# A change to a kernel

A Trainium2 kernel in raw Bass. Each change is traced through the code before it is run; then its result is given, and at the end why.

## The inputs

From the reference program:

~~~python
D_MODEL = 1024
BATCH = 1
SEQ = 512
DEPTH = 2
CTX_LEN = 256
GRID_W = 64
HEAD_DIM = 64
N_GROUPS = 4
GROUP_HEADS = D_MODEL // (N_GROUPS * HEAD_DIM)
GW = GROUP_HEADS * HEAD_DIM
D_MIX = N_GROUPS * GW
DIFF_HALF = HEAD_DIM // 2
Q_BLOCK = 128
ROPE_BASE = 10000.0
DECAY_LORA = 64
ICLR_LORA = 64
GATE_LORA = 128
RWKV_GN_EPS = 64e-5
RWKV_COLS = 3 * GW + 2 * DECAY_LORA + 2 * ICLR_LORA + GATE_LORA
GDN_CONV = 3
GDN_CHUNK = 64
GDN_COLS = 4 * GW + 4 * GROUP_HEADS
WIN_H = 8
WIN_W = 16
ATTN_COLS = 3 * GW
IN_COLS = ATTN_COLS + RWKV_COLS + GDN_COLS + ATTN_COLS
PEER_HEADS = 8
PEER_KEYS = 128
PEER_EXPERTS = PEER_KEYS * PEER_KEYS
PEER_QDIM = 256
PEER_HALF = PEER_QDIM // 2
PEER_TOPK = 16
PEER_BLOCK = 128
DN_ALPHA = (2 * DEPTH) ** 0.25
DN_BETA = (8 * DEPTH) ** -0.25
LN_EPS = 1e-5
kernel_name = 'hybrid_diffusion_parallel_groups_peer'
F32 = jnp.float32
~~~

The reference program's inputs, by name, type and shape:

~~~text
x: float32 [1, 512, 1024]
c: float32 [1, 1024]
ctx: float32 [1, 256, 1024]
c_ctx: float32 [1024]
w_ada: float32 [2, 1024, 6144]
b_ada: float32 [2, 6144]
w_in: float32 [2, 1024, 3728]
w_out: float32 [2, 1024, 1024]
ln_mix_g: float32 [2, 1024]
ln_mix_b: float32 [2, 1024]
ln_ffn_g: float32 [2, 1024]
ln_ffn_b: float32 [2, 1024]
diff_lam: float32 [2, 4, 32]
diff_norm_g: float32 [2, 64]
rwkv_mu: float32 [2, 2, 1152]
rwkv_w0: float32 [2, 2, 256]
rwkv_w2: float32 [2, 2, 64, 256]
rwkv_a0: float32 [2, 2, 256]
rwkv_a2: float32 [2, 2, 64, 256]
rwkv_g2: float32 [2, 128, 256]
rwkv_kk: float32 [2, 256]
rwkv_ka: float32 [2, 256]
rwkv_rk: float32 [2, 4, 64]
rwkv_ln_g: float32 [2, 256]
rwkv_ln_b: float32 [2, 256]
gdn_conv: float32 [2, 3, 768]
gdn_a_log: float32 [2, 2, 4]
gdn_dt_bias: float32 [2, 2, 4]
gdn_norm_g: float32 [2, 64]
nat_rpb: float32 [2, 4, 15, 31]
peer_wq: float32 [2, 1024, 2048]
peer_keys: float32 [2, 8, 2, 128, 128]
peer_u: float32 [2, 16384, 1024]
peer_v: float32 [2, 16384, 1024]
~~~

## The kernel

This version passes the check below. Parts that the changes do not touch are left out, as marked.

~~~python
from contextlib import ExitStack, contextmanager
import numpy as np
import concourse.bass as bass
import concourse.mybir as mybir
F32 = mybir.dt.float32
U32 = mybir.dt.uint32
ALU = mybir.AluOpType
ACT = mybir.ActivationFunctionType
X = mybir.AxisListType.X
P = 128
D = 1024
SEQ = 512
CTX = 256
TOK = CTX + SEQ
TILES = TOK // P
CTX_TILES = CTX // P
DEPTH = 2
# ... lines 18 to 36 left out
C = 64
# ... lines 38 to 43 left out
ALPHA = (2 * DEPTH) ** 0.25
# ... lines 45 to 67 left out
    for part, pos in ((0, t // GRID_W), (1, t % GRID_W)):
# ... lines 69 to 92 left out
def stage(nc, *names, pool_dmas=False):
    with ExitStack() as es:
        sems = [es.enter_context(nc.semaphore(n)) for n in names]
# ... lines 96 to 112 left out
def sbuf(nc, l, name, shape, dt=F32):
    return nc.sbuf_tensor(f"{name}{l}", shape, dt)
# ... lines 115 to 118 left out
    def link(ins):
        count[0] += 1
        ins.then_inc(sem, 1)
        eng.wait_ge(sem, count[0])
        return ins
# ... lines 124 to 126 left out
def over_rows(row, *shape):
    return row.unsqueeze(0).to_broadcast([P] + list(row.shape))
def ln_first(v, link, x, stats, mv, var_ready):
    for k in range(2):
        link(v.bn_stats(stats[:, k, :], x[:, k * 512:(k + 1) * 512]))
    link(v.bn_aggr(mv[:, 0:2], stats[:, :, :].rearrange("p a b -> p (a b)")))
    v.tensor_scalar(mv[:, 2:3], mv[:, 1:2], LN_EPS, None, ALU.add).then_inc(var_ready, 1)
def ln_last(v, link, out, x, mv, std_ready, n):
    v.wait_ge(std_ready, n)
    link(v.reciprocal(mv[:, 4:5], mv[:, 3:4]))
    link(v.tensor_scalar(out, x, mv[:, 0:1], mv[:, 4:5], ALU.subtract, ALU.mult))
# ... lines 138 to 142 left out
def kind_of(i):
    return 1 if i < CTX_TILES else 0
# ... lines 145 to 206 left out
        sb = lambda n, sh: es.enter_context(sbuf(nc, l, n, sh))
# ... lines 208 to 214 left out
        sb = lambda n, sh: es.enter_context(sbuf(nc, l, "qk_" + n, sh))
# ... lines 216 to 287 left out
def attend_stage(nc, l, t, s, b, consts):
    tiles = list(range(CTX_TILES, TILES)) + (list(range(CTX_TILES)) if l + 1 < DEPTH else [])
    pairs = [(i, h) for i in tiles for h in range(HEADS)]
    NX, NT = len(pairs), len(tiles)
# ... lines 292 to 298 left out
        sb = lambda n, sh: es.enter_context(sbuf(nc, l, "at_" + n, sh))
# ... lines 300 to 590 left out
    first, end = col, col + wide
# ... lines 592 to 601 left out
    for tiles in ((0, 1), (2, 3), (4, 5)):
# ... lines 603 to 611 left out
def inflow_stage(nc, l, t, s, consts):
# ... lines 613 to 625 left out
    with ExitStack() as es:
        sb = lambda n, sh: es.enter_context(sbuf(nc, l, "pp_" + n, sh))
# ... lines 628 to 630 left out
        stats, mv = [sb(f"stats{u}", [P, 2, 6]) for u in range(2)], [sb(f"mv{u}", [P, 8]) for u in range(2)]
# ... lines 632 to 656 left out
        with stage(nc, *names, pool_dmas=True) as (block, *sems):
# ... lines 658 to 662 left out
            h_in, w_in, gone = (h0_in, h1_in), (w0_in, w1_in), (gone0, gone1, gone2)
# ... lines 664 to 669 left out
            def _(sp):
                wv = t["w_in"][l].rearrange("(k p) n -> p k n", p=P)
                def load_h(i):
                    if i >= 2:
                        sp.wait_ge(ring_done, norm_job[(i - 2, 1)] + 1)
                    sp.dma_start(h[i % 2][:], s["h"][i]).then_inc(h_in[i % 2], 16)
# ... lines 676 to 705 left out
                loads = [(mu[:, 0], over_rows(t["rwkv_mu"][l, 0])), (mu[:, 2], over_rows(t["rwkv_mu"][l, 1])), (g2[:], t["rwkv_g2"][l]),
# ... lines 707 to 817 left out
            def _(act):
# ... lines 819 to 857 left out
                def sigmoids(i):
# ... lines 859 to 869 left out
                    act.activation(n8[:, 2, :], n8[:, 1, :], ACT.Sqrt).then_inc(groot_ready, 1)
# ... lines 871 to 906 left out
            def _(v):
                link = chained(v, dve_step)
                def norm(i):
                    hh, m = h[i % 2], mv[i % 2]
                    v.wait_ge(h_in[i % 2], 16 * (i // 2 + 1))
# ... lines 912 to 914 left out
                def prepare(i):
# ... lines 916 to 985 left out
                    for d in range(2):
# ... lines 987 to 989 left out
                        last = v.tensor_tensor(quantity(out, d, 3), heads_of(e_in[:, d]), heads_of(r), ALU.mult)
# ... lines 991 to 1001 left out
                    for d in range(2):
                        hs = slice(d * HEADS, (d + 1) * HEADS)
                        for n, (src, by) in enumerate(((gk, bg), (gk, beta), (gk, None), (gq, None), (gq, egc), (gk, egap), (gval, beta))):
                            if by is None:
                                last = v.tensor_copy(quantity(gout, d, n), heads_of(src))
                            else:
                                last = v.tensor_tensor(quantity(gout, d, n), heads_of(src), heads_bc(by[:, hs]), ALU.mult)
# ... lines 1009 to 1030 left out
def load_scans(eng, s, i, dst, landed):
    for k in range(2):
        for d in range(2):
            src = s["scan"][k, d].rearrange("c t g -> (c t) g")[i * P + (0 if d == 0 else 8 * C):i * P + (0 if d == 0 else 8 * C) + P, :]
            eng.dma_start(dst[:, k, d], src).then_inc(landed, 16)
# ... lines 1036 to 1040 left out
def scan_stats(v, link, x, sq, q, part, var_ready):
# ... lines 1042 to 1051 left out
    else:
        link(v.tensor_scalar(q[:, 2, 0:HEADS], q[:, 1, 0:HEADS], 1.0 / HD, GN_EPS, ALU.mult, ALU.add))
        v.tensor_scalar(q[:, 2, HEADS:], q[:, 1, HEADS:], 1.0 / HD, NORM_EPS, ALU.mult, ALU.add).then_inc(var_ready, 1)
def scan_scaled(v, link, x, q, part, lg, lb, gg, rp, gp, y, y_ready):
# ... lines 1056 to 1065 left out
    else:
        link(v.tensor_tensor(y[:, GW:2 * GW], yb, rp[:, 1], ALU.mult))
        v.tensor_tensor(y[:, 2 * GW:3 * GW], yc, gp[:], ALU.mult).then_inc(y_ready, 1)
def chunk_stage(nc, l, t, s, wq, lent, consts):
    first = mix_tiles(l)[0]
# ... lines 1071 to 1074 left out
    with ExitStack() as es:
        sb = lambda n, sh: es.enter_context(sbuf(nc, l, "ch_" + n, sh))
# ... lines 1077 to 1110 left out
        with stage(nc, *names, *[f"nat_in{u}" for u in range(SLOTS_IN)]) as (block, *sems):
            (masks_in, zeroed, diag_ready, dg_done, raw_ready, du_ready, dd_ready, ddm_ready, t_done, t_copied, at_done, at0_ready, at1_ready,
             g_done, g_kept, m_ready, begun0, begun1, flip0_done, flip1_done, xt0_ready, xt1_ready, xy0_done, xy1_done, xy0_ready, xy1_ready,
             z0_done, z1_done, rhs_done, rhs0_ready, rhs1_ready, n_done, nn0_ready, nn1_ready, ds_done, st0_ready, st1_ready,
             o_done, o_ready, dec_ready, dve_step, stored0, stored1, wq_in, y0_in, po_var, po_root, y0_ready, *nat_in) = sems
            begun, flip_done, xt_ready, xy_done, xy_ready, z_done = (begun0, begun1), (flip0_done, flip1_done), (xt0_ready, xt1_ready), (xy0_done, xy1_done), (xy0_ready, xy1_ready), (z0_done, z1_done)
            rhs_ready, nn_ready, st_ready, stored = (rhs0_ready, rhs1_ready), (nn0_ready, nn1_ready), (st0_ready, st1_ready), (stored0, stored1)
# ... lines 1118 to 1121 left out
            def store_output(eng, c, k, b):
                n, back = kept.index(c), 11 - c if c < CTX_CHUNKS else 23 - c
                for d, place in ((0, c), (1, back)):
                    eng.dma_start(s["scan"][k, d, place].rearrange("t (a b e) -> b t a e", a=2, b=2)[b],
                                  half(oo[n % 2], b)[:, k, 2 * d:2 * d + 2]).then_inc(stored[n % 2], 16)
            def chunk_used(eng, c):
                eng.wait_ge(ds_done, 2 * c + 2)
                if c in kept:
                    eng.wait_ge(o_done, kept.index(c) + 1)
            @block.sync
            def _(sp):
# ... lines 1133 to 1145 left out
                def store(c):
                    if c not in kept:
                        return
                    sp.wait_ge(o_ready, kept.index(c) + 1)
# ... lines 1150 to 1159 left out
                def load_first():
# ... lines 1161 to 1167 left out
                    for u in range(2):
                        sp.wait_ge(stored[u], 16 * 8 * len([c for n, c in enumerate(kept) if c <= last and n % 2 == u]))
                    load_scans(sp, s, first, first_row["ys"], y0_in)
                    load_factors(sp, s, first, first_row["rp"], first_row["gp"], first_row["y"], y0_in)
                    for dst, src in (("lg", "rwkv_ln_g"), ("lb", "rwkv_ln_b"), ("gg", "gdn_norm_g")):
                        sp.dma_start(first_row[dst], over_rows(t[src][l])).then_inc(y0_in, 16)
# ... lines 1174 to 1182 left out
                sp.wait_ge(y0_in, 16 * 11)
                for u in range(2):
                    sp.wait_ge(stored[u], 16 * 8 * (len(kept) // 2))
# ... lines 1186 to 1199 left out
            def _(pe):
# ... lines 1201 to 1230 left out
                def differences(c):
                    pe.wait_ge(diag_ready, c + 1)
# ... lines 1233 to 1353 left out
            def _(act):
                def keep_turned(c, g):
# ... lines 1356 to 1358 left out
                    act.activation(tp[g][c % 3][:], ps[:, A_BANKS[(0, 2, 0, 2, 1)[g]], 0:len(PAIRS[g])], ACT.Copy).then_inc(t_copied, 1)
                def keep_xy(c, lev):
                    for k in range(2):
                        act.wait_ge(xy_done[k], STEPS * c + lev)
                        act.activation(my[k][:], ps[:, B_BANK[k], 0], ACT.Copy).then_inc(xy_ready[k], 1)
# ... lines 1364 to 1372 left out
                def keep_right(c):
                    act.wait_ge(rhs_done, 2 * c + 1)
                    act.activation(rhs[0][:], ps[:, S_BANK[0], 0], ACT.Copy).then_inc(rhs_ready[0], 1)
                def keep_solution(c):
                    act.wait_ge(n_done, 2 * c + 1)
                    act.activation(nn[0][:], ps[:, S_BANK[0], 0], ACT.Copy, scale=-1.0).then_inc(nn_ready[0], 1)
                def keep_outputs(c):
                    if c in kept:
                        n = kept.index(c)
                        if n >= 2:
                            act.wait_ge(stored[n % 2], 16 * 8 * (n // 2))
                        act.wait_ge(o_done, n + 1)
                        act.activation(oo[n % 2][:], ps[:, O_BANK], ACT.Copy).then_inc(o_ready, 1)
                for d in range(2):
                    load_natural(act, 0, 1, d)
                for it in range(CHUNKS + 2):
# ... lines 1389 to 1415 left out
                    if it == CHUNKS:
                        act.wait_ge(po_var, 1)
                        act.activation(first_row["rr"][:, 3, :], first_row["rr"][:, 2, :], ACT.Sqrt).then_inc(po_root, 1)
# ... lines 1419 to 1422 left out
            def _(v):
# ... lines 1424 to 1426 left out
                def diagonal(c):
# ... lines 1428 to 1430 left out
                    v.tensor_tensor(diag[:], eye_s, gc(c), ALU.mult).then_inc(diag_ready, 1)
# ... lines 1432 to 1499 left out
                def first_stats(part):
                    if part == 0:
                        v.wait_ge(y0_in, 16 * 11)
                    scan_stats(v, link, first_row["ys"], first_row["sq"], first_row["rr"], part, po_var)
                def first_scaled(part):
                    if part == 0:
                        v.wait_ge(po_root, 1)
# ... lines 1507 to 1551 left out
                        begin(a)
                    if B:
                        join(b, 5)
                first_scaled(2)
def post_norm_first(v, link, z, y, gate, stats, mv, var_ready):
# ... lines 1557 to 1568 stand in the diff
        z = [sb(f"z{u}", [P, D]) for u in range(2)]
        y, ys, rp, gp, rr = [[first_row[n], sb(f"{n}1", sh)] for n, sh in
                             (("y", [P, D]), ("ys", [P, 2, 2, GW]), ("rp", [P, 2, GW]), ("gp", [P, GW]), ("rr", [P, 6, 2 * HEADS]))]
        lg, lb, gg, sq = [first_row[n] for n in ("lg", "lb", "gg", "sq")]
        yT = [sb("yT", [P, KT, P])[:], b["tb"][1][:].rearrange("p (k n) -> p k n", k=KT)]
        stats, mv = sb("stats", [P, 2, 6]), sb("mv", [P, 8])
# ... lines 1575 to 1588 stand in the diff
                    if j >= 2:
                        if j > 2:
                            sp.wait_ge(y_ready, j - 2)
                        sp.wait_ge(turn_done, 2 * (j - 1))
                    load_scans(sp, s, tiles[j], ys[j % 2], y_in[j % 2])
# ... lines 1594 to 1611 stand in the diff
                load_y(1)
                for k in range(1, 4):
                    load_w(k)
                load_h(0)
                for dst, src in ((g[:], over_rows(t["ln_mix_g"][l])), (bb[:], over_rows(t["ln_mix_b"][l]))):
                    sp.dma_start(dst, src).then_inc(keys_in, 16)
                sp.dma_start(b["mod"][:], over_rows(s["mods"][l][kind_of(tiles[0]), 3 * D:5 * D]).rearrange("p (a n) -> p a n", a=2)).then_inc(r["q"]["mod_in"], 16)
                for dst, src in ((b["keys"][:], t["keys"][l]), (b["iota"][:], t["k_iota"])):
                    sp.dma_start(dst, src).then_inc(keys_in, 16)
                load_h(1)
                load_y(2)
# ... lines 1623 to 1634 stand in the diff
                    if j:
                        pe.wait_ge(y_ready, j)
                        pe.wait_ge(yT_ready, 2 * j)
                    if j == 2:
                        pe.wait_ge(r["q"]["q_ready"], 2)
                        pe.wait_ge(r["q"]["s_ready"], 2)
                    for h in range(2):
                        for k in range(4):
                            kk = 4 * h + k
                            tr = pe.transpose(ps[:, 4 + h, k * P:(k + 1) * P], y[j % 2][:, kk * P:(kk + 1) * P], consts["ident"][:])
# ... lines 1645 to 1652 stand in the diff
                        for h in range(2):
                            mm = pe.matmul(ps[:, mix_bank(j) + h, :], yT[j % 2][:, k, :], w[:, k, h * 512:(h + 1) * 512], start=(k == 0), stop=(k == KT - 1))
                    mm.then_inc(mix_done, 1)
                turn_y(0)
                mix(0)
# ... lines 1658 to 1660 left out
                pe.wait_ge(keys_in, 64)
# ... lines 1662 to 1671 left out
            def _(act):
                def po_roots(j):
                    act.wait_ge(po_var, j)
                    act.activation(rr[j % 2][:, 3, :], rr[j % 2][:, 2, :], ACT.Sqrt).then_inc(po_root, 1)
                def z_root(j):
                    act.wait_ge(z_var, j + 1)
                    act.activation(mv[:, 3:4], mv[:, 2:3], ACT.Sqrt).then_inc(z_std, 1)
                def turned_y(j):
                    if j >= 2:
                        act.wait_ge(mix_done, j - 1)
# ... lines 1682 to 1687 stand in the diff
                turned_y(1)
                z_root(0)
                route_root(act, r, 0)
                for n in range(2):
                    route_turned(act, r, 0, n)
# ... lines 1693 to 1696 left out
                for q in range(2):
                    route_keep_scores(act, r, 0, q)
                po_roots(3)
                turned_y(2)
# ... lines 1701 to 1716 stand in the diff
                def po_first(j):
                    u = j % 2
                    v.wait_ge(y_in[u], 128 * ((j + 1) // 2))
                    for part in range(4):
                        scan_stats(v, link, ys[u], sq, rr[u], part, po_var)
                def po_last(j):
                    u = j % 2
                    v.wait_ge(po_root, j)
                    for part in range(3):
# ... lines 1726 to 1734 stand in the diff
                    ln_first(v, link, x, stats, mv, z_var)
                def post_last(j):
                    x = z[j % 2]
                    ln_last(v, link, x[:], x[:], mv, z_std, j + 1)
                    if j == 0:
                        v.wait_ge(keys_in, 64)
                    link(v.tensor_tensor(x[:], x[:], g[:], ALU.mult))
                    v.tensor_tensor(x[:], x[:], bb[:], ALU.add).then_inc(z_ready, 1)
                def route_steps(first, last):
                    for n in range(first, last):
                        route_half_step(v, link, r, 0, n, r["q"]["half_slot"])
# ... lines 1746 to 1749 left out
                v.wait_ge(z_ready, 1)
# ... lines 1751 to 1758 left out
                route_steps(0, 8)
                if NT > 4:
                    po_first(4)
                    route_steps(8, 10)
                    po_last(4)
                    route_steps(10, 12)
# ... lines 1765 to 1786 stand in the diff
def top16(v, link, src, spare, vals, inds):
    link(v.max(vals[:, 0:8], src))
    link(v.max_index(inds[:, 0:8], vals[:, 0:8], src))
    link(v.match_replace(out=spare, in_to_replace=vals[:, 0:8], in_values=src, imm_value=-3e38))
# ... lines 1791 to 1798 left out
    sb = lambda n, sh, dt=F32: es.enter_context(sbuf(nc, l, "ro_" + n, sh, dt))
# ... lines 1800 to 1809 left out
def route_turn(pe, r, p):
    b, q, ps, n = r["b"], r["q"], r["ps"], p - r["first"]
    pe.wait_ge(q["tb_ready"], n + 1)
# ... lines 1813 to 1842 left out
def route_root(act, r, p):
    b, q, n = r["b"], r["q"], p - r["first"]
    act.wait_ge(q["var_ready"], n + 1)
    act.activation(b["mv"][:, 3:4], b["mv"][:, 2:3], ACT.Sqrt).then_inc(q["std_ready"], 1)
def route_turned(act, r, p, h):
    b, q, n = r["b"], r["q"], p - r["first"]
    act.wait_ge(q["tr_done"], 2 * n + h + 1)
    act.activation(b["tbT"][:, 4 * h:4 * h + 4, :].rearrange("p k n -> p (k n)"), r["ps"][:, r["tr_banks"][h]], ACT.Copy).then_inc(q["tbT_ready"], 1)
def route_keep_queries(act, r, p, g):
# ... lines 1852 to 1855 left out
    act.activation(b["qT"][:, g % 2].rearrange("p k n -> p (k n)"), r["ps"][:, banks[g % len(banks)]], ACT.Copy).then_inc(q["q_ready"], 1)
def route_keep_scores(act, r, p, g):
# ... lines 1858 to 1861 left out
    act.activation(b["sc"][:, 4 * g:4 * g + 4, :].rearrange("p k n -> p (k n)"), r["ps"][:, banks[g % len(banks)]], ACT.Copy).then_inc(q["s_ready"], 1)
def route_exps(act, r, p, heads=slice(0, PH), ready="gap_ready", done="exp_ready", n=None):
    b, q = r["b"], r["q"]
    act.wait_ge(q[ready], p - r["first"] + 1 if n is None else n)
# ... lines 1866 to 1878 stand in the diff
    link(v.tensor_tensor(x[:], x[:], b["mod"][:, 0, :], ALU.add))
    v.sem_inc(q["tb_ready"], 1)
    v.sem_inc(q["mod_free"], 1)
def route_search(v, link, r, hp):
# ... lines 1883 to 1898 left out
    for x, (op, by) in enumerate(((ALU.logical_shift_right, 4), (ALU.bitwise_and, 15))):
# ... lines 1900 to 1921 left out
    link(v.tensor_scalar(i0[:, hs], i0[:, hs], r["consts"]["layer"][:, 2:3], None, ALU.add))
# ... lines 1923 to 1945 left out
HALF_STEPS = 21
def route_half_step(v, link, r, part, n, slot_ready):
    q, hs = r["q"], HALF_HEADS[part]
    if n < 8:
        v.wait_ge(q[("s_ready", "half_s_kept")[part]], n // 4 + 1)
# ... lines 1951 to 1957 left out
    elif n < 20:
        route_extract(v, link, r, hs, n - 14)
    else:
        route_finish(v, link, r, 0, hs, slot_ready, q["half_exp"], 1)
HALF_QUERY_AT = [1 + j for j in range(8)]
HALF_SCORE_AT = [6, 10]
# ... lines 1964 to 1970 stand in the diff
EXPS_AT = 72 + 5 * 9 // 2 + 1
def peer_stage(nc, l, t, s, b, wq, lent, consts, out):
    tiles = mix_tiles(l)
    NT = len(tiles)
    N = NT * SLOTS
    kind = lambda p: tiles[p] < CTX_TILES
    changes = lambda p: p > 0 and kind(p) != kind(p - 1)
    loads = lambda p: sum(changes(x) for x in range(1, p + 1))
    with ExitStack() as es:
        sb = lambda n, sh, dt=F32: es.enter_context(sbuf(nc, l, "pe_" + n, sh, dt))
        g, bb = lent[:, 1, 0:D], lent[:, 1, D:2 * D]
# ... lines 1982 to 1998 stand in the diff
            def row_here(eng, n):
                eng.wait_ge(row_in[n % RING], 16 * (n // RING + 1))
            @block.gpsimd
            def _(pool):
                for n in range(N):
# ... lines 2004 to 2007 left out
                    if n >= RING:
                        old = n - RING
                        pool.wait_ge(pe_used, old + 1)
                    k = n % SLOTS
                    gather_row(pool, t["peer_uv"], ring[:, n % RING, :], slot[n // SLOTS % 3][:, k:k + 1]).then_inc(row_in[n % RING], 16)
                pool.wait_ge(pe_used, N)
            @block.sync
            def _(sp):
                def route_loads(p):
                    if p >= 2:
# ... lines 2018 to 2023 stand in the diff
                        sp.dma_start(mod[:], over_rows(s["mods"][l][kind_of(tiles[p]), 3 * D:5 * D]).rearrange("p (a n) -> p a n", a=2)).then_inc(mod_in, 16)
# ... lines 2025 to 2030 stand in the diff
                def store(p):
# ... lines 2032 to 2050 stand in the diff
                    p, k = n // SLOTS, n % SLOTS
                    if k == 0 and p >= 2:
                        pe.wait_ge(z_ready, p - 1)
                    pe.wait_ge(diag_ready, n + 1)
                    row_here(pe, n)
# ... lines 2056 to 2058 left out
                    mm.then_inc(pe_used, 1)
# ... lines 2060 to 2070 left out
                for step in range(N):
                    p, k = step // SLOTS, step % SLOTS
                    weigh(step)
                    if p == 0 and k in HALF_QUERY_AT:
                        half_query(HALF_QUERY_AT.index(k))
                    if p == 0 and k in HALF_SCORE_AT:
                        half_scores(HALF_SCORE_AT.index(k))
                    if p + 1 < NT:
                        at = late(p, k)
# ... lines 2080 to 2086 stand in the diff
                        if at in SCORE_AT:
                            route_scores(pe, r, p + 1, SCORE_AT.index(at))
            @block.scalar
            def _(act):
                def root(m, ready, done, n):
                    act.wait_ge(ready, n)
                    act.activation(m[:, 3:4], m[:, 2:3], ACT.Sqrt).then_inc(done, 1)
                def weight(n):
                    p, k = n // SLOTS, n % SLOTS
                    col = slice(k, k + 1)
                    act.wait_ge(dots_done, n + 1)
                    act.activation(wts[p % 2][:, col], raw[p % 2][:, col], ACT.Gelu).then_inc(gelu_done, 1)
                    act.wait_ge(gelu_done, n + 1)
                    act.activation(wts[p % 2][:, col], wts[p % 2][:, col], ACT.Copy, scale=gates[p % 2][:, col]).then_inc(w_ready, 1)
                    act.wait_ge(w_ready, n + 1)
                    if n >= DIAGS:
                        act.wait_ge(pe_used, n - DIAGS + 1)
                    act.activation(diag[:, n % DIAGS, :], consts["ident"][:], ACT.Copy, scale=wts[p % 2][:, col]).then_inc(diag_ready, 1)
                def half_keep_queries(g):
                    act.wait_ge(half_q_done, g + 1)
                    act.activation(b["qT"][:, g].rearrange("p k n -> p (k n)"), ps[:, g], ACT.Copy).then_inc(half_q_kept, 1)
                def half_keep_scores(g):
                    act.wait_ge(half_s_done, g + 1)
                    act.activation(b["sc"][:, 8 + 4 * g:12 + 4 * g, :].rearrange("p k n -> p (k n)"), ps[:, 2 + g], ACT.Copy).then_inc(half_s_kept, 1)
                for step in range(N):
                    p, k = step // SLOTS, step % SLOTS
                    weight(step)
                    if p and k == 6:
                        root(ymv, y_var, y_std, p)
                    if p == 0 and k - 1 in HALF_QUERY_AT[3::4]:
                        half_keep_queries(HALF_QUERY_AT[3::4].index(k - 1))
                    if p == 0 and k - 1 in HALF_SCORE_AT:
                        half_keep_scores(HALF_SCORE_AT.index(k - 1))
                    if p == 0 and k == HALF_EXPS_AT:
# ... lines 2121 to 2130 stand in the diff
                            if p == 0 and at - 1 == SCORE_AT[0]:
                                act.wait_ge(half_slot, 1)
                            route_keep_scores(act, r, p + 1, SCORE_AT.index(at - 1))
                        if at == EXPS_AT:
                            route_exps(act, r, p + 1)
                root(ymv, y_var, y_std, NT)
            @block.vector
            def _(v):
                link = chained(v, dve_step)
                def dot(n):
# ... lines 2141 to 2143 left out
                    v.scalar_tensor_tensor(row, row, 1.0, tb[p % 2][:], ALU.mult, ALU.mult, accum_out=raw[p % 2][:, k:k + 1]).then_inc(dots_done, 1)
                def post(p, part):
                    if part == 0:
                        v.wait_ge(pe_used, SLOTS * (p + 1))
                        v.wait_ge(gate_in, 16 * (1 + loads(p)))
                        link(v.tensor_tensor(y[:], y_of(p), gate[:], ALU.mult))
                    elif part == 1:
                        v.wait_ge(res_in, 16 * (p + 1))
                        link(v.scalar_tensor_tensor(z[:], z[:], ALPHA, y[:], ALU.mult, ALU.add))
                    elif part == 2:
                        ln_first(v, link, z, ystats, ymv, y_var)
                    elif part == 3:
                        ln_last(v, link, z[:], z[:], ymv, y_std, p + 1)
                    elif part == 4:
                        if p == 0:
                            v.wait_ge(const_in, 32)
# ... lines 2160 to 2165 stand in the diff
                    if p and 3 <= k < 6:
                        post(p - 1, k - 3)
# ... lines 2168 to 2176 stand in the diff
                    if p == 0 and k in HALF_AT:
                        route_half_step(v, link, r, 1, HALF_AT[k], half_slot)
                for part in range(6):
                    post(NT - 1, part)
def build(nc, t, out):
    with ExitStack() as es:
        dram = lambda n, s: nc.dram_tensor(n, s, F32, kind="Internal").ap()
        s = {
            "cond": dram("cond_dram", (P, KT, 32)),
            "h": dram("h_dram", (TILES + 1, P, D)),
# ... lines 2187 to 2192 stand in the diff
            "gd": dram("gd_dram", (2 * TILES, 2, 2, 2, C, 7, 2, HD)),
            "gdcol": dram("gdcol_dram", (2 * TILES * 2, 2, 2, C, HEADS)),
            "gdpost": dram("gdpost_dram", (TILES, P, GW)),
            "scan": dram("scan_dram", (2, 2, 24, C, GW)),
        }
        consts = {}
        for name, key in (("ident", "k_ident"), ("sums", "k_sums"), ("rows", "k_rows")):
            ap = t[key]
            consts[name] = es.enter_context(nc.sbuf_tensor("c_" + name, list(ap.shape), F32))
# ... lines 2202 to 2252 left out
~~~

## The check

Each version is built for the chip and then run in the instruction-level simulator with its race detector on. The run must end, and the outputs must be finite and agree with the reference within bounds. A version can fail by a data race, a semaphore race, a deadlock, NaN or inf, wrong values, a read of memory that it has not written, or a refusal by the build. The simulator fills memory that was never written with NaN and refuses most reads of bytes that still belong to an earlier tile.

## Change 1, to the kernel above

~~~diff
--- before.py
+++ after.py
@@ -1557,12 +1557,11 @@
     link(v.tensor_tensor(y, y, gate, ALU.mult))
     link(v.scalar_tensor_tensor(z[:], z[:], ALPHA, y, ALU.mult, ALU.add))
     ln_first(v, link, z, stats, mv, var_ready)
+FIRST_LATE = 2
 def outflow_stage(nc, l, t, s, b, w, wq, lent, consts):
     tiles = mix_tiles(l)
     first_row = first_rows(lent)
     NT = len(tiles)
-    changes = lambda j: j > 0 and (tiles[j] < CTX_TILES) != (tiles[j - 1] < CTX_TILES)
-    loads = lambda j: 1 + sum(changes(x) for x in range(1, j + 1))
     with ExitStack() as es:
         sb = lambda n, sh: es.enter_context(sbuf(nc, l, "mx_" + n, sh))
         g, bb, gate = sb("g", [P, D]), sb("b", [P, D]), lent[:, 1, 2 * D:3 * D]
@@ -1575,14 +1574,15 @@
         ps = es.enter_context(psum(nc, l, "mx_ps", [P, 8, 512]))
         mix_bank = lambda j: (6, 0)[j % 2]
         mixed = lambda j: ps[:, mix_bank(j):mix_bank(j) + 2].rearrange("p a b -> p (a b)")
-        names = ["w0_in", "w1_in", "w2_in", "w3_in", "keys_in", "y0_in", "y1_in", "h0_in", "h1_in", "gate_in", "po_var", "po_root", "y_ready", "turn_done", "yT_ready", "mix_done", "mix_free", "z_var", "z_std",
-                 "z_ready", "stored"]
+        names = ["w0_in", "w1_in", "w2_in", "w3_in", "keys_in", "y0_in", "y1_in", "h0_in", "h1_in", "gate_in", "po_var", "po_root", "y_ready", "turn_done", "yT_ready", "mix_done", "mix_free", "mix_kept", "z_var", "z_std",
+                 "z_ready", "stored0", "stored1"]
         with stage(nc, *names, *ROUTE_SEMS) as (block, *sems):
-            (w0_in, w1_in, w2_in, w3_in, keys_in, y0_in, y1_in, h0_in, h1_in, gate_in, po_var, po_root, y_ready, turn_done, yT_ready, mix_done, mix_free, z_var, z_std,
-             z_ready, stored, *rs) = sems
+            (w0_in, w1_in, w2_in, w3_in, keys_in, y0_in, y1_in, h0_in, h1_in, gate_in, po_var, po_root, y_ready, turn_done, yT_ready, mix_done, mix_free, mix_kept, z_var, z_std,
+             z_ready, stored0, stored1, *rs) = sems
+            stored = (stored0, stored1)
             y_in, h_in, w_in = (y0_in, y1_in), (h0_in, h1_in), (w0_in, w1_in, w2_in, w3_in)
             r = {"b": b, "q": dict(zip(ROUTE_SEMS, rs)), "ps": ps, "q_banks": (2, 4), "s_banks": (3, 5), "tr_banks": (4, 5), "wq": wq,
-                 "consts": consts, "first": 0, "tb_from": z[0], "mod_loads": lambda p: 1}
+                 "consts": consts, "first": 0, "tb_from": lambda p: z[0], "mod_loads": lambda p: 1}
             @block.sync
             def _(sp):
                 def load_y(j):
@@ -1594,18 +1594,16 @@
                     if j > 1:
                         load_factors(sp, s, tiles[j], rp[j % 2][:], gp[j % 2][:], y[j % 2], y_in[j % 2])
                 def load_h(j):
-                    if j >= 2:
-                        sp.wait_ge(stored, 16 * (j - 1))
-                    if j == 2:
-                        sp.wait_ge(r["q"]["tb_ready"], 1)
-                    sp.dma_start(z[j % 2][:], s["h"][tiles[j]]).then_inc(h_in[j % 2], 16)
-                    if j == 0 or changes(j):
-                        if j:
-                            sp.wait_ge(z_ready, j)
+                    sp.dma_start(z[j][:], s["h"][tiles[j]]).then_inc(h_in[j], 16)
+                    if j == 0:
                         sp.dma_start(gate[:], over_rows(s["mods"][l][kind_of(tiles[j]), 2 * D:3 * D])).then_inc(gate_in, 16)
                 def store(j):
-                    sp.wait_ge(z_ready, j + 1)
-                    sp.dma_start(s["h"][tiles[j]], z[j % 2][:]).then_inc(stored, 16)
+                    if j < FIRST_LATE:
+                        sp.wait_ge(z_ready, j + 1)
+                        sp.dma_start(s["h"][tiles[j]], z[j][:]).then_inc(stored[j], 16)
+                    else:
+                        sp.wait_ge(mix_kept, j - FIRST_LATE + 1)
+                        sp.dma_start(s["mix"][tiles[j]], z[j % 2][:]).then_inc(stored[j % 2], 16)
                 def load_w(k):
                     sp.dma_start(w[:, 2 * k:2 * k + 2], t["w_out"][l].rearrange("(k p) n -> p k n", p=P)[:, 2 * k:2 * k + 2]).then_inc(w_in[k], 16)
                 load_w(0)
@@ -1623,12 +1621,12 @@
                 load_y(3)
                 for j in range(2, NT):
                     store(j - 2)
-                    load_h(j)
                     if j + 2 < NT:
                         load_y(j + 2)
                 store(NT - 2)
                 store(NT - 1)
-                sp.wait_ge(stored, 16 * NT)
+                for u in range(2):
+                    sp.wait_ge(stored[u], 16 * NT // 2)
             @block.tensor
             def _(pe):
                 def turn_y(j):
@@ -1645,8 +1643,10 @@
                         tr.then_inc(turn_done, 1)
                 def mix(j):
                     pe.wait_ge(yT_ready, 2 * j + 2)
-                    if j >= 2:
+                    if 2 <= j < 2 + FIRST_LATE:
                         pe.wait_ge(mix_free, j - 1)
+                    elif j >= 2:
+                        pe.wait_ge(mix_kept, j - 1 - FIRST_LATE)
                     for k in range(KT):
                         if j == 0 and k % 2 == 0:
                             pe.wait_ge(w_in[k // 2], 16)
@@ -1682,6 +1682,12 @@
                     for h in range(2):
                         act.wait_ge(turn_done, 2 * j + h + 1)
                         act.activation(yT[j % 2][:, 4 * h:4 * h + 4, :].rearrange("p k n -> p (k n)"), ps[:, 4 + h], ACT.Copy).then_inc(yT_ready, 1)
+                def keep_mix(j):
+                    act.wait_ge(mix_done, j + 1)
+                    act.wait_ge(stored[j % 2], 16 * (j // 2))
+                    if j == 2:
+                        act.wait_ge(r["q"]["tb_ready"], 1)
+                    act.activation(z[j % 2][:], mixed(j), ACT.Copy).then_inc(mix_kept, 1)
                 load_factors(act, s, tiles[1], rp[1][:], gp[1][:], y[1], y_in[1])
                 turned_y(0)
                 po_roots(1)
@@ -1701,16 +1707,18 @@
                 turned_y(3)
                 if NT > 4:
                     po_roots(4)
+                    keep_mix(2)
                     turned_y(4)
                     po_roots(5)
+                    keep_mix(3)
+                    turned_y(5)
                     route_exps(act, r, 0, HALF_HEADS[0], "half_gap", "half_exp", 1)
-                    z_root(2)
-                    turned_y(5)
+                    keep_mix(4)
+                    keep_mix(5)
                 else:
+                    keep_mix(2)
                     route_exps(act, r, 0, HALF_HEADS[0], "half_gap", "half_exp", 1)
-                    z_root(2)
-                for j in range(3, NT):
-                    z_root(j)
+                    keep_mix(3)
             @block.vector
             def _(v):
                 link = chained(v, r["q"]["dve_step"])
@@ -1726,9 +1734,9 @@
                         scan_scaled(v, link, ys[u], rr[u], part, lg, lb, gg, rp[u], gp[u], y[u], y_ready)
                 def post_first(j):
                     v.wait_ge(mix_done, j + 1)
-                    v.wait_ge(gate_in, 16 * loads(j))
-                    v.wait_ge(h_in[j % 2], 16 * (j // 2 + 1))
-                    x = z[j % 2]
+                    v.wait_ge(gate_in, 16)
+                    v.wait_ge(h_in[j], 16)
+                    x = z[j]
                     link(v.tensor_tensor(mixed(j), mixed(j), gate[:], ALU.mult))
                     v.scalar_tensor_tensor(x[:], x[:], ALPHA, mixed(j), ALU.mult, ALU.add).then_inc(mix_free, 1)
                     v.wait_ge(mix_free, j + 1)
@@ -1765,22 +1773,10 @@
                     po_first(5)
                     route_steps(12, 14)
                     po_last(5)
-                    post_first(2)
-                    route_steps(14, 15)
-                    post_last(2)
-                    route_steps(15, 20)
+                    route_steps(14, HALF_STEPS)
                 else:
-                    route_steps(8, 14)
-                    post_first(2)
-                    route_steps(14, 15)
-                    post_last(2)
-                    route_steps(15, 20)
-                for j in range(3, NT):
-                    post_first(j)
-                    if j == 3:
-                        route_steps(20, 21)
-                    post_last(j)
-RING = 8
+                    route_steps(8, HALF_STEPS)
+RING = 6
 DIAGS = 8
 def gather_row(pool, table, dst, index):
     return pool.indirect_dma_start(dst, None, table, bass.IndirectOffsetOnAxis(ap=index, axis=0))
@@ -1866,13 +1862,14 @@
     act.activation(b["ex"][:, heads], b["best"][:, heads], ACT.Exp).then_inc(q[done], 1)
 def route_norm_first(v, link, r, p):
     b, q, n = r["b"], r["q"], p - r["first"]
-    if r["tb_from"] is None:
+    src = r["tb_from"](p)
+    if src is None:
         v.wait_ge(q["tb_in"], 16 * (n + 1))
-    ln_first(v, link, r["tb_from"] or b["tb"][p % 2], b["stats"], b["mv"], q["var_ready"])
+    ln_first(v, link, src or b["tb"][p % 2], b["stats"], b["mv"], q["var_ready"])
 def route_norm_last(v, link, r, p):
     b, q, n = r["b"], r["q"], p - r["first"]
     x = b["tb"][p % 2]
-    ln_last(v, link, x[:], (r["tb_from"] or x)[:], b["mv"], q["std_ready"], n + 1)
+    ln_last(v, link, x[:], (r["tb_from"](p) or x)[:], b["mv"], q["std_ready"], n + 1)
     if r["mod_loads"](p):
         v.wait_ge(q["mod_in"], 16 * r["mod_loads"](p))
     link(v.tensor_tensor(x[:], x[:], b["mod"][:, 1, :], ALU.mult))
@@ -1964,7 +1961,10 @@
 HALF_AT = {8 + 8 * n // 5: n for n in range(HALF_STEPS)}
 HALF_EXPS_AT = 8 + 8 * 13 // 5 + 1
 LATE = 10
-QUERY_AT = [19 + 8 * j // 3 for j in range(16)]
+MIX_AT = (10, 11, 12, 14, 15, 16)
+MIX_ROOT_AT = 13
+NORM_AT = lambda p: (11, 12, 13, 16) if p + 1 < FIRST_LATE else (17, 18, 19, 22)
+QUERY_AT = [25 + 7 * j // 3 for j in range(16)]
 SCORE_AT = [QUERY_AT[4 * g + 3] + 3 for g in range(4)]
 SEARCH_AT = {SCORE_AT[n // 4] + 2 + 2 * (n % 4): n for n in range(16)}
 SEARCH_AT.update({72 + 5 * n // 2: 16 + n for n in range(ROUTE_STEPS - 16)})
@@ -1982,17 +1982,21 @@
         z, y, gate = [lent[:, 0, n * D:(n + 1) * D] for n in range(3)]
         ring, diag = sb("ring", [P, RING, 2 * D]), lent[:, 1, 2 * D:3 * D].rearrange("p (n m) -> p n m", n=DIAGS)
         tb, mod, slot, gates = b["tb"], b["mod"], b["slot"], b["gates"]
+        late_z, late_gate, late_g, late_b = [sb(n, [P, D]) for n in ("late_z", "late_gate", "late_g", "late_b")]
+        late_mv = sb("late_mv", [P, 8])
         raw, wts = [[sb(f"{n}{u}", [P, SLOTS]) for u in range(2)] for n in ("raw", "wts")]
         ystats, ymv = sb("ystats", [P, 2, 6]), sb("ymv", [P, 8])
         ps = es.enter_context(psum(nc, l, "pe_ps", [P, 8, 512]))
         y_bank = lambda p: 4 + 2 * (p % 2)
         y_of = lambda p: ps[:, y_bank(p):y_bank(p) + 2].rearrange("p a b -> p (a b)")
-        names = ["const_in", "dots_done", "pe_used", "gelu_done", "w_ready", "diag_ready", "res_in", "gate_in", "y_var", "y_std", "z_ready", "stored"]
+        names = ["const_in", "dots_done", "pe_used", "gelu_done", "w_ready", "diag_ready", "res_in", "gate_in", "y_var", "y_std", "z_ready", "stored",
+                 "mix_in", "late_in", "late_var", "late_std", "late_ready", "late_stored"]
         with stage(nc, *names, *[f"row_in{k}" for k in range(RING)], *ROUTE_SEMS, pool_dmas=True) as (block, *sems):
             const_in, dots_done, pe_used, gelu_done, w_ready, diag_ready, res_in, gate_in, y_var, y_std, z_ready, stored = sems[:12]
-            row_in, rs = sems[12:12 + RING], sems[12 + RING:]
+            mix_in, late_in, late_var, late_std, late_ready, late_stored = sems[12:18]
+            row_in, rs = sems[18:18 + RING], sems[18 + RING:]
             r = {"b": b, "q": dict(zip(ROUTE_SEMS, rs)), "ps": ps, "q_banks": (0, 1), "s_banks": (2, 3), "tr_banks": (0, 1), "wq": wq,
-                 "consts": consts, "first": 1, "tb_from": None, "mod_loads": loads}
+                 "consts": consts, "first": 1, "tb_from": lambda p: late_z if p >= FIRST_LATE else None, "mod_loads": loads}
             tb_in, mod_in, mod_free, tb_ready, slot_ready, half_slot, dve_step = [r["q"][n] for n in ("tb_in", "mod_in", "mod_free", "tb_ready", "slot_ready", "half_slot", "dve_step")]
             half_q_done, half_q_kept, half_s_done, half_s_kept = [r["q"][n] for n in ("half_q_done", "half_q_kept", "half_s_done", "half_s_kept")]
             late = lambda p, k: k - LATE if p == 0 else k
@@ -2018,6 +2022,10 @@
                         sp.wait_ge(tb_ready, p - 1)
                         sp.wait_ge(dots_done, SLOTS * (p - 1))
                     sp.dma_start(tb[p % 2][:], s["h"][tiles[p]]).then_inc(tb_in, 16)
+                    if p >= FIRST_LATE:
+                        if p > FIRST_LATE:
+                            sp.wait_ge(late_stored, 16 * (p - FIRST_LATE))
+                        sp.dma_start(late_z[:], s["mix"][tiles[p]]).then_inc(mix_in, 16)
                     if changes(p):
                         if p >= 2:
                             sp.wait_ge(mod_free, p - 1)
@@ -2025,6 +2033,8 @@
                 def post_loads(p):
                     if p:
                         sp.wait_ge(stored, 16 * p)
+                    if p >= FIRST_LATE:
+                        sp.wait_ge(late_stored, 16 * (p - FIRST_LATE + 1))
                     sp.dma_start(z[:], s["h"][tiles[p]]).then_inc(res_in, 16)
                     if p == 0 or changes(p):
                         sp.dma_start(gate[:], over_rows(s["mods"][l][kind_of(tiles[p]), 5 * D:6 * D])).then_inc(gate_in, 16)
@@ -2032,19 +2042,27 @@
                     sp.wait_ge(z_ready, p + 1)
                     first = (tiles[p] - CTX_TILES) * P
                     sp.dma_start(s["h"][tiles[p]] if l + 1 < DEPTH else out[first:first + P, :], z[:]).then_inc(stored, 16)
+                def store_late(p):
+                    sp.wait_ge(late_ready, p - FIRST_LATE + 1)
+                    sp.dma_start(s["h"][tiles[p]], late_z[:]).then_inc(late_stored, 16)
                 sp.wait_ge(dots_done, 4)
                 route_loads(1)
                 for dst, src in ((g[:], over_rows(t["ln_ffn_g"][l])), (bb[:], over_rows(t["ln_ffn_b"][l]))):
                     sp.dma_start(dst, src).then_inc(const_in, 16)
                 post_loads(0)
+                for dst, src in ((late_gate, s["mods"][l][kind_of(tiles[FIRST_LATE]), 2 * D:3 * D]), (late_g, t["ln_mix_g"][l]), (late_b, t["ln_mix_b"][l])):
+                    sp.dma_start(dst[:], over_rows(src)).then_inc(late_in, 16)
                 for p in range(NT):
                     if p and p + 1 < NT:
                         route_loads(p + 1)
                     if p:
                         store(p - 1)
                         post_loads(p)
+                        if p + 1 < NT:
+                            store_late(p + 1)
                 store(NT - 1)
                 sp.wait_ge(stored, 16 * NT)
+                sp.wait_ge(late_stored, 16 * (NT - FIRST_LATE))
             @block.tensor
             def _(pe):
                 def weigh(n):
@@ -2080,7 +2098,7 @@
                         if p == 0 and k == 16:
                             pe.wait_ge(half_q_kept, 2)
                             pe.wait_ge(half_s_kept, 2)
-                        if k == 16:
+                        if k == NORM_AT(p)[3]:
                             route_turn(pe, r, p + 1)
                         if at in QUERY_AT:
                             route_query(pe, r, p + 1, QUERY_AT.index(at))
@@ -2121,10 +2139,13 @@
                         route_exps(act, r, 0, HALF_HEADS[1], "half_gap", "half_exp", 1)
                     if p + 1 < NT:
                         at = late(p, k)
-                        if k == 12:
+                        if p + 1 >= FIRST_LATE and k == MIX_ROOT_AT:
+                            act.wait_ge(late_var, p + 2 - FIRST_LATE)
+                            act.activation(late_mv[:, 3:4], late_mv[:, 2:3], ACT.Sqrt).then_inc(late_std, 1)
+                        if k == NORM_AT(p)[1]:
                             route_root(act, r, p + 1)
-                        if k in (17, 18):
-                            route_turned(act, r, p + 1, k - 17)
+                        if k - NORM_AT(p)[3] in (1, 2):
+                            route_turned(act, r, p + 1, k - NORM_AT(p)[3] - 1)
                         if at - 1 in QUERY_AT[3::4]:
                             route_keep_queries(act, r, p + 1, QUERY_AT[3::4].index(at - 1))
                         if at - 1 in SCORE_AT:
@@ -2160,6 +2181,24 @@
                         link(v.tensor_tensor(z[:], z[:], g[:], ALU.mult))
                     else:
                         v.tensor_tensor(z[:], z[:], bb[:], ALU.add).then_inc(z_ready, 1)
+                def mix_post(p, part):
+                    n = p - FIRST_LATE
+                    if part == 0:
+                        v.wait_ge(mix_in, 16 * (n + 1))
+                        v.wait_ge(late_in, 48)
+                        link(v.tensor_tensor(late_z[:], late_z[:], late_gate[:], ALU.mult))
+                    elif part == 1:
+                        v.wait_ge(tb_in, 16 * p)
+                        link(v.scalar_tensor_tensor(late_z[:], tb[p % 2][:], ALPHA, late_z[:], ALU.mult, ALU.add))
+                    elif part == 2:
+                        ln_first(v, link, late_z, ystats, late_mv, late_var)
+                    elif part == 3:
+                        ln_last(v, link, late_z[:], late_z[:], late_mv, late_std, n + 1)
+                    elif part == 4:
+                        link(v.tensor_tensor(late_z[:], late_z[:], late_g[:], ALU.mult))
+                    else:
+                        v.tensor_tensor(late_z[:], late_z[:], late_b[:], ALU.add).then_inc(late_ready, 1)
+                        v.wait_ge(late_ready, n + 1)
                 for step in range(N):
                     p, k = step // SLOTS, step % SLOTS
                     dot(step)
@@ -2168,9 +2207,11 @@
                     if p and 7 <= k < 10:
                         post(p - 1, k - 4)
                     if p + 1 < NT:
-                        if k == 11:
+                        if p + 1 >= FIRST_LATE and k in MIX_AT:
+                            mix_post(p + 1, MIX_AT.index(k))
+                        if k == NORM_AT(p)[0]:
                             route_norm_first(v, link, r, p + 1)
-                        if k == 13:
+                        if k == NORM_AT(p)[2]:
                             route_norm_last(v, link, r, p + 1)
                         if late(p, k) in SEARCH_AT:
                             route_step(v, link, r, p + 1, SEARCH_AT[late(p, k)])
@@ -2187,6 +2228,7 @@
             "mods": [dram(f"mods{l}_dram", (2, 6 * D)) for l in range(DEPTH)],
             "p": dram("p_dram", (TOK + 4, IN_COLS)),
             "y": dram("y_dram", (TOK, D)),
+            "mix": dram("mix_dram", (TILES, P, D)),
             "rw": dram("rw_dram", (2 * TILES, 2, 2, 2, C, 5, 2, HD)),
             "rwdec": dram("rwdec_dram", (2 * TILES * 2, 2, GW)),
             "rwpost": dram("rwpost_dram", (TILES, P, 2, GW)),
~~~

### Trace

1. Hunks in order.
 - Outflow head: `FIRST_LATE = 2`; `changes` and `loads` go.
 - Outflow semaphores: `mix_kept` is added and `stored` splits in two; `tb_from` becomes a function.
 - Outflow sync: `load_h` only for j = 0, 1; `store(j >= 2)` sends `z[j % 2]` to `s["mix"]`.
 - Outflow tensor: `mix(j)` waits on `mix_kept` from j = 4.
 - Outflow scalar: `keep_mix` copies banks 6-7 or 0-1 to `z`; `z_root(2..)` goes.
 - Outflow vector: the gate load is single; posts from 2 on go. `RING` 8 to 6.
 - Route: `tb_from(p)`; `MIX_AT`, `NORM_AT`, `QUERY_AT` change.
 - Peer: four [P, D] tiles, `late_mv`, six semaphores, `mix_post`, mix loads and late stores.
 - Build: DRAM `mix`.

2. Space. `ring` loses 2 rows of 2·1024·4 bytes, 16384 per partition. Four `late_*` tiles add 4·4096 = 16384, and `late_mv` adds 32. The net growth is 32 bytes; the total cannot be formed. Peer semaphores grow by 6 - 2 = 4, outflow by 2.

3. Does one gate per group suffice? Outflow loads the gate of `tiles[0]` for tiles 0 and 1; `late_gate` is of `kind_of(tiles[FIRST_LATE])` for all others. With NT = 6 this needs the two context tiles, 0 and 1, ahead of the other four. `mix_tiles` is left out. `load_first` filters `c <= last`, and `store_output` puts chunk c backward at `11 - c` for context. `load_scans` reads places 2i+8 and 2i+9 for d = 1: tile 0 needs chunks 3 and 2, tile 2 needs 11 and 10. In layer 0 an early cut of the stores has a use if tile 0 is first, and none if tile 2 is. That supports the context-first order, without printing it. Layer 1 has four tiles of kind 0.

4. Overwriting `z` in outflow. `keep_mix(2)` waits `mix_done >= 3`, `stored0 >= 16`, `tb_ready >= 1`. The first store is after `z_ready 1`, and `tb_ready` follows the linked reads of `z[0]` in the route norm. `keep_mix(3)` waits `stored1 >= 16`, which follows `z_ready 2`. j = 4 and 5 wait for 32, which stores 2 and 3 bring after `mix_kept` 1 and 2. The final wait is 16·6//2 = 48 on each, or 32 for NT = 4. No two stores in flight share a semaphore, since store 2 on `stored0` needs `mix_kept 1`, which followed the 16. Reuse of `z` is ordered.

5. PSUM. `mix(2)` and `mix(3)` wait `mix_free` 1 and 2, met by the two remaining `post_first` calls. `mix(4)` rewrites banks 6-7 after `mix_kept >= 1`; `mix(5)` rewrites 0-1 after 2. ACT may read PSUM and write SBUF, and each ACT read follows `mix_done`. The increment sits on the copy itself, so it marks completion, as the Trainium skill's PSUM page asks. A bank overlap with PE is excluded.

6. Could the new ACT order lock outflow? ACT runs `turned_y(3)`, `po_roots(4)`, `keep_mix(2)`, `turned_y(4)`, `po_roots(5)`, `keep_mix(3)`, `turned_y(5)`. Part of the PE order is left out. `keep_mix(2)` needs mix(2), with `yT_ready` 6 already given. Even with `turn_y(4)` ahead of mix(2), that turn needs `yT_ready` 8, given by `turned_y(3)`, and `y_ready` 4, which rests on `po_root` 4, both earlier on ACT. `keep_mix(3)` needs mix(3); even with `turn_y(5)` ahead of it, `y_ready` 5 rests on `po_root` 5, again earlier. `turned_y(5)` already demanded `mix_done` 4.
 On SP, `load_y(4)` follows store(0) and `load_y(5)` follows store(1), both on `z_ready` from posts before the late section. Store(2) comes after `load_y(5)`, so nothing loads behind `mix_kept`. `route_steps(14, HALF_STEPS)` awaits the exps, which come after `turned_y(5)`; its `y_ready` 5 is from `po_last(5)`, earlier on vector. No cycle results. For NT = 4, `keep_mix(2)` ahead of the exps needs only mix(2) and store(0).

7. Peer loads for tile 2. SP at p = 1 calls `route_loads(2)`: `tb_ready >= 1`, `dots_done >= 128`, then `tb[0]` and `late_z`. `mix_post(2, 0)` waits `mix_in` 16 and `late_in` 48, the full total of three DMAs. Part 1 waits `tb_in >= 32`; loads 1 and 2 make 32, and the second is issued after `tb_ready` 1, so partial counts do not mix. Each byte of `late_z` comes from `mix[2]`, stored in outflow.

8. Reload of `late_z` for tile 3. `late_stored >= 16` covers the store, but does it cover the route norm, which reads `late_z` later, at k = 17 and 19? The preceding wait in `route_loads(3)` is `tb_ready >= 2`; tile 1 gives 1 and tile 2 gives 2, after its linked `ln_last`. So both readers are covered. The last, `route_loads(5)`, waits `tb_ready` 4 and `late_stored` 48.

9. DRAM `h`. `store_late(2)` overwrites h[2] after `late_ready` 1, whose vector chain waited `tb_in`, so the old read has landed. `post_loads(2)` waits `late_stored >= 16` before reading. For p = 5 it waits 64, with `store_late` called for 2, 3, 4, 5. The final 16·(6-2) = 64 agrees. The Trainium skill's DMA page says order needs the completion semaphore; every one of these has it.

10. SP order against vector. At p = 1: `route_loads(2)`, store(0) (`z_ready` 1 at k = 9), `post_loads(1)`, `store_late(2)` (`late_ready` at k = 16). At p = 2, `route_loads(3)` needs dots 256 and serves vector at k = 10 of tile 2. At tile 2, k = 3, post(1) needs only residual 1, loaded earlier. No load waits on a later consumer.

11. `mix_post` on vector: k = 10, 11, 12, 14, 15, 16. Part 2 raises `late_var`; ACT at k = 13 waits p + 2 - 2 = 1 for p = 1. ACT's weight at 13 needs dot 13, issued before part 3 at k = 14. `ystats` is shared with post at k = 5, but both chain through `link`. Part 5 waits for its own `late_ready`, so the norm at 17 reads finished data.

12. Route schedule. `NORM_AT(1)` = (17, 18, 19, 22); ACT turns at 23, 24. `QUERY_AT` is 25, 27, 29, 32, 34, 36, 39, 41, 43, 46, 48, 50, 53, 55, 57, 60. `SCORE_AT` is 35, 44, 53, 63, and ACT keeps at 36, 45, 54, 64. Search keys are 37..43, 46..52, 55..61, 65..71 in steps of 2; the last is 71, below 72, so `update` overwrites none. For p = 0 everything shifts by 10: the search begins at 47, the half steps end at 8+32 = 40, and ACT's `half_slot` wait is at 46.

13. `RING = 6`. Gather n waits `pe_used` n-5, and `row_here` uses the same `RING`. PE at 22 needs `tb_ready` from vector step 19, ACT at 18 needs step 17, and vector 14 needs ACT 13. None asks another engine to run six rows ahead.

14. Weighing. No printed line breaks. The riskiest access is the reload of `late_z`, closed by `tb_ready >= p - 1` together with `late_stored`. What remains is the unprinted tile order and the 32-byte growth. The forecast is a pass.

Verdict before the run: it passes the check (chance of passing: 84 in 100).

### Result

The version passed the check. It also gave the right result on a Trainium2 chip.

## Why change 1 passed

A near version failed with a semaphore race:

~~~text
SemaphoreRace: Activation (I-14181) waits for semaphore $155 stored >= 48, which can be met by SP (I-13843) (incremented it to 48) and also by SP (I-13845) (incremented it to 64): on hardware the wait may pass after either.
~~~

From that version to this one:

~~~diff
--- before.py
+++ after.py
@@ -1576,8 +1576,9 @@
         mixed = lambda j: ps[:, mix_bank(j):mix_bank(j) + 2].rearrange("p a b -> p (a b)")
         names = ["w0_in", "w1_in", "w2_in", "w3_in", "keys_in", "y0_in", "y1_in", "h0_in", "h1_in", "gate_in", "po_var", "po_root", "y_ready", "turn_done", "yT_ready", "mix_done", "mix_free", "mix_kept", "z_var", "z_std",
-                 "z_ready", "stored"]
+                 "z_ready", "stored0", "stored1"]
         with stage(nc, *names, *ROUTE_SEMS) as (block, *sems):
             (w0_in, w1_in, w2_in, w3_in, keys_in, y0_in, y1_in, h0_in, h1_in, gate_in, po_var, po_root, y_ready, turn_done, yT_ready, mix_done, mix_free, mix_kept, z_var, z_std,
-             z_ready, stored, *rs) = sems
+             z_ready, stored0, stored1, *rs) = sems
+            stored = (stored0, stored1)
             y_in, h_in, w_in = (y0_in, y1_in), (h0_in, h1_in), (w0_in, w1_in, w2_in, w3_in)
             r = {"b": b, "q": dict(zip(ROUTE_SEMS, rs)), "ps": ps, "q_banks": (2, 4), "s_banks": (3, 5), "tr_banks": (4, 5), "wq": wq,
@@ -1600,8 +1601,8 @@
                     if j < FIRST_LATE:
                         sp.wait_ge(z_ready, j + 1)
-                        sp.dma_start(s["h"][tiles[j]], z[j][:]).then_inc(stored, 16)
+                        sp.dma_start(s["h"][tiles[j]], z[j][:]).then_inc(stored[j], 16)
                     else:
                         sp.wait_ge(mix_kept, j - FIRST_LATE + 1)
-                        sp.dma_start(s["mix"][tiles[j]], z[j % 2][:]).then_inc(stored, 16)
+                        sp.dma_start(s["mix"][tiles[j]], z[j % 2][:]).then_inc(stored[j % 2], 16)
                 def load_w(k):
                     sp.dma_start(w[:, 2 * k:2 * k + 2], t["w_out"][l].rearrange("(k p) n -> p k n", p=P)[:, 2 * k:2 * k + 2]).then_inc(w_in[k], 16)
@@ -1625,5 +1626,6 @@
                 store(NT - 2)
                 store(NT - 1)
-                sp.wait_ge(stored, 16 * NT)
+                for u in range(2):
+                    sp.wait_ge(stored[u], 16 * NT // 2)
             @block.tensor
             def _(pe):
@@ -1683,5 +1685,5 @@
                 def keep_mix(j):
                     act.wait_ge(mix_done, j + 1)
-                    act.wait_ge(stored, 16 * (j - 1))
+                    act.wait_ge(stored[j % 2], 16 * (j // 2))
                     if j == 2:
                         act.wait_ge(r["q"]["tb_ready"], 1)
~~~

The easiest place to break is the reuse of `z` in the outflow. `keep_mix(4)` overwrites `z[0]`, which `store(2)` may still be sending to `s["mix"]`. `act.wait_ge(stored[j % 2], 16 * (j // 2))` keeps it right: for j = 4 it asks `stored0` for 32, given by stores 0 and 2. The next increment of `stored0` is `store(4)`, which waits for `mix_kept` 3, and `keep_mix(4)` gives that only after its own wait. `stored1` works the same way for `z[1]`.

The near version had one `stored` and waited `16 * (j - 1)`, which is 48 for j = 4. `store(3)` needs only `mix_kept` 2, which `keep_mix(3)` gives before that wait. So stores 2 and 3 can be in flight together. The message reports 48 reachable by the SP increments to 48 and to 64. With 16 per store on one semaphore these are the third and fourth stores, 2 and 3, and only `keep_mix(4)` waits for 48.

The checker's rule is that an increment which a wait did not count, and by which the wait can also be met in place of a counted one, must be ordered after the wait or after the increments that the wait counted; store 3's increment is ordered after neither. The Trainium skill's DMA page gives the chip side: the engines of a DMA finish independently, so two DMAs in flight on one semaphore can fill the count before the earlier one has landed. On a chip the near version could overwrite `z[0]` during its store (not run). The version shown passed both the simulator and the chip.

The trace in hindsight. The forecast was right. Step 4 decided it: "No two stores in flight share a semaphore" is exactly what separates this version from the near one, although step 14 ranked the `late_z` reload as riskier.

Three side remarks are false or too wide. Step 6, "needs only mix(2) and store(0)": `keep_mix(2)` also waits for `tb_ready` 1, as step 4 had said. Step 10, "post(1) needs only residual 1": at k = 3, part 0 waits for `pe_used` 256 and `gate_in` 16; the residual wait, `res_in` 32, comes with part 1 at k = 4. Step 12, "For p = 0 everything shifts by 10": only the steps tested through `late(p, k)` shift; the norm and the turn are tested on `k`, and `NORM_AT(0)` is (11, 12, 13, 16). None of these creates a cycle.

Step 3 inferred the tile order from left-out `mix_tiles`, step 6 worked around left-out PE lines, and step 2 could not form the space total. The pass settles that the space fits and that these orders do no harm in the runs made.

To carry over. When a buffer pair is refilled after its DMA stores, check whether the next store can be issued before the refill's wait is met; if it can, give each buffer its own completion semaphore, and confirm that its next increment lies behind that wait or behind the increments that the wait counts.
